# A change to a kernel

A Trainium2 kernel in raw Bass. Each change is traced through the code before it is run; then its result is given, and at the end why.

## The inputs

From the reference program:

~~~python
D_MODEL = 1024
BATCH = 1
SEQ = 512
DEPTH = 2
HG_HEADS = 4
HG_DIM = 128
HG_WIDTH = HG_HEADS * HG_DIM
HG_CHUNK = 64
NSA_HEADS = 8
NSA_KV_HEADS = 2
NSA_GROUP = NSA_HEADS // NSA_KV_HEADS
NSA_DIM = 64
NSA_WIDTH = NSA_HEADS * NSA_DIM
NSA_KV_WIDTH = NSA_KV_HEADS * NSA_DIM
CMP_LEN = 32
CMP_STRIDE = 16
CMP_HIDDEN = 256
SLC_LEN = 64
SLC_TOP = 16
SLC_QBLOCK = 32
WINDOW = 512
SWA_QBLOCK = 128
N_BRANCH = 3
MIX_WIDTH = HG_WIDTH + NSA_WIDTH
D_FF = ((8 * D_MODEL + 3 * 256 - 1) // (3 * 256)) * 256
ROPE_THETA = 10000.0
RMS_EPS = 1e-6
NEG = -1e30
FORCED_SCORE = 1e9
IN_SPLITS = (HG_WIDTH, HG_WIDTH, HG_WIDTH, HG_WIDTH, NSA_WIDTH,
             NSA_KV_WIDTH, NSA_KV_WIDTH, NSA_KV_WIDTH, NSA_KV_WIDTH, NSA_KV_WIDTH, NSA_KV_WIDTH,
             NSA_HEADS * N_BRANCH)
IN_WIDTH = sum(IN_SPLITS)
IN_SPLIT_POINTS = tuple(int(v) for v in np.cumsum(IN_SPLITS)[:-1])
DEPTH_2 = 1
HEAD_DIM = 64
FOX_HEADS = 8
FOX_WIDTH = FOX_HEADS * HEAD_DIM
DIFF_HEADS = 4
def setup_inputs(seed=0):
    out = dict(first_inputs(seed))
    for name, value in second_inputs(seed + 1).items():
        if name != "x":
            out[name + "_2"] = value
    return out
def setup_inputs(seed=0):
    import zlib
    import numpy as np
    out = dict(_drawn_inputs(seed))
    spreads = {}
    factors = {'hg_lb_logits': 5.621,
     'q_gain': 4.261,
     'k_gain': 4.115,
     'cmp_pe_k': 3.168,
     'g_mix_2': 3.455,
     'b_fgate_2': 4.58,
     'lambda_q2_2': 3.255,
     'lambda_k2_2': 8.0,
     'g_diff_sub_2': 7.875,
     'g_cross_2': 8.0,
     'g_mem_2': 8.0,
     'g_ffn_2': 2.915,
     'b_group_2': 8.0,
     'b_expert_2': 8.0,
     'g_final_2': 2.757}
    for name, (base, spread) in spreads.items():
        noise = np.random.default_rng([zlib.crc32(name.encode()), seed]).standard_normal(out[name].shape)
        drawn = base * np.exp(spread * noise) if base else spread * noise
        out[name] = __import__('jax').numpy.asarray(drawn.astype(out[name].dtype))
    for name, factor in factors.items():
        out[name] = (out[name] * factor).astype(out[name].dtype)
    return out
~~~

## The kernel

This version passes the check below. Parts that the changes do not touch are left out, as marked.

~~~python
from contextlib import ExitStack
import numpy as np
import concourse.bass as bass
from concourse import mybir
F32 = mybir.dt.float32
F32R = mybir.dt.float32r
BF16 = mybir.dt.bfloat16
I32 = mybir.dt.int32
ALU = mybir.AluOpType
ACT = mybir.ActivationFunctionType
AX = mybir.AxisListType
P = 128
T = 512
D = 1024
KO = D // P
QT = T // P
# ... lines 17 to 22 left out
MEM = 256
# ... lines 24 to 54 left out
EV = dict(
# ... lines 56 to 62 left out
    f=4, ln=4, kd=4, kqexp=4, ediff=4, eexp=4, e=4, gram=16, at=16, qk=4,
# ... lines 64 to 67 left out
    ket=3, kec=3, osum=4, oc=4, ds=3, s=3,
# ... lines 69 to 75 left out
def build(nc, ring_w, xT_in, cols_in, misc_in, tabs_in, masks_in, par_in, sel_in, pos_in, memT_in, gfin_in,
          w_gate, w_up, w_down, hm_dram, y_dram, out):
    ctx = ExitStack()
    with ctx:
        def sb(name, shape, dt=F32):
            return ctx.enter_context(nc.sbuf_tensor(name, shape, dt))
        PS = ctx.enter_context(nc.psum_tensor("PS", [P, 8, 512], F32))
# ... lines 83 to 101 left out
        mats = sb("mats", [P, 5 * P + 1])
# ... lines 103 to 108 left out
        ones_d, ones_h, ones_64, rotm, ident = (mats[:, i * P:i * P + P] for i in range(5))
        valid0 = mats[:, 5 * P:5 * P + 1]
# ... lines 111 to 150 left out
        sqe = at_(0, KO, T)
# ... lines 152 to 155 left out
        msq = at_(16384, KO, MEM)
        merged = sga[:, 0:8, :]
        weight = dict(G=(arena[:, 8192:12288], arena[:, 0:4096]), U=(arena[:, 12288:16384], arena[:, 4096:8192]),
                      D=(arena[:, 16384:20480], xraw[:, KO * T:]))
# ... lines 160 to 168 left out
        memn = sb("memn", [P, KO, MEM])
# ... lines 170 to 186 left out
        PT8 = [sq2[:, u // 2, MEM * (u % 2):MEM * (u % 2) + MEM] for u in range(4)]
        Pr6 = (rrs[:, 0, :], rrs[:, 1, :], lnb, ftmp[:, 0, :], ftmp[:, 1, :], qgn[:, 0, :])
        Pr6c = Pr6[:4] + (ftmp[:, 1, 0:MEM], ftmp[:, 1, MEM:2 * MEM])
# ... lines 190 to 200 left out
        sems = {k: ctx.enter_context(nc.semaphore(k)) for k in EV}
# ... lines 202 to 216 left out
        ckT = ekb[:, 1, :].rearrange("p (a b) -> p a b", b=MEM)
        cvt = ekb[:, 2, :].rearrange("p (a b) -> p a b", b=MEM)
# ... lines 219 to 277 left out
        def nth(name, l, n):
            return l * EV[name] + (n + CREDIT.get(name, 0))
        NSA_BANKS = (0, 1, 7)
        NSA_QT = 18
        def nsa_items():
            items = []
            for qt in range(QT):
                q = slice(qt * P, qt * P + P)
                n = P * (qt + 1)
                bank = 5 + (qt + 1) % 2
                for br in range(2):
                    for h in (0, 4, 1, 5, 2, 6, 3, 7):
# ... lines 290 to 292 left out
                        pv = [(PS[64 * g:64 * g + 64, bank, P * j:P * j + P],
# ... lines 294 to 297 left out
                    for g in range(2):
# ... lines 299 to 302 left out
                        pv = [(PS[64 * g:64 * g + 64, bank, P * j:P * j + P], VC[:, g, j, :], 0) for j in range(4)]
# ... lines 304 to 332 left out
        def cross_pairs(m0, turn, scaled):
            pairs = []
            for m in range(8):
                qt, i = m // 2, m % 2
                its = []
                for c in range(2):
                    half = slice(64 * c, 64 * c + 64)
                    its.append(dict(k=2 * (m0 + m) + c, sc=[(0, MEM, cqT[half, i, qt * P:qt * P + P], ckT[half, i, :])]))
                pairs.append(dict(m=m0 + m, qt=qt, n=MEM, nb=2, fox=True, i=i, its=its,
# ... lines 342 to 347 left out
        TURN_PAIR = [p["m"] for p in BL2 + CROSS for _ in p["turns"]]
# ... lines 349 to 369 left out
        done = slice(0, (QT - 1) * P)
        y_mix = [(fq if j < 4 else dq)[:, j % 4, done] for j in range(8)]
# ... lines 372 to 374 left out
        def _(sp):
# ... lines 376 to 379 left out
            sp.dma_start(mats[:, :], tabs_in[:, 2 * T:2 * T + 5 * P + 1]).then_inc(s_mats, 16)
# ... lines 381 to 450 left out
        def _(pool):
            def split(base, t, second=None):
                pool.wait_ge(slot[t % RING], base * (16 // RING) + 16 * (t // RING + 1))
                hi = whi[:, t % 2, :] if second is None else second
                if second is None:
# ... lines 456 to 480 left out
            with pool.Fori(0, DEPTH) as l:
                base = l * T_LAYER
                for t in range(T_FFI):
                    for j, at in enumerate(DECAYED_AT):
                        if at == t:
# ... lines 486 to 559 left out
        def _(act_e):
# ... lines 561 to 565 left out
            def norm_rstd(l, n, hn, m, mem=False, sqe=sqe):
                ln_exp_tables()
                w = MEM if mem else T
                for c in range(KO):
                    if hn is not None:
                        act_e.wait_ge(sems["h"], nth("h", l, 8 * hn + c + 1 - 8))
                    if not mem:
                        nc.scalar.activation(sqe[:, c, :], xT[:, c, :], ACT.Square).then_inc(sems["sq"], 1)
# ... lines 574 to 578 left out
                if m is not None:
# ... lines 580 to 625 left out
            def step(l, kind, i):
# ... lines 627 to 706 left out
                elif kind == "ket":
                    act_e.wait_ge(sems["ket"], nth("ket", l, i + 1))
                    nc.scalar.activation(keT[:, i, :, :], PS[:, 5 - i % 2, :].rearrange("p (a b) -> p a b", b=P),
                                         ACT.Identity).then_inc(sems["kec"], 1)
# ... lines 711 to 741 left out
            def step2(kind, i):
                l = DEPTH
                if kind == "norm":
                    norm_rstd(l, *NORMS2[i], mem=i == 1, sqe=xn if i == 3 else sqe)
# ... lines 746 to 802 left out
            def attend_nsa(l):
                ln_exp_tables()
                for s in range(len(NSA) + NSA_V + 1):
# ... lines 806 to 830 left out
                    if qt is not None:
# ... lines 832 to 851 left out
            def attend_block2(l):
                ln_exp_tables()
                for m in range(len(BL2) + B2_V):
# ... lines 855 to 865 left out
                    for c in late_chunks(m):
# ... lines 867 to 870 left out
                        nc.scalar.activation(xh[:, c, done], y_mix[c], ACT.Identity).then_inc(sems["yh"], 1)
# ... lines 872 to 890 left out
                    if len(BL2) <= m < len(BL2) + 2:
                        i = 32 + m - len(BL2)
                        act_e.wait_ge(sems["tile"], nth("tile", l, tile2_of(i) + 1))
                        nc.scalar.activation(ckT[:, i - 32, :], PS[:, (2, 7)[i % 2], 0:MEM], ACT.Identity
# ... lines 895 to 898 left out
                for st in range(2):
                    nc.scalar.activation(cvt[:, st, :], PS[:, (2, 7)[st], 0:MEM], ACT.Identity).then_inc(sems["cv"], 1)
# ... lines 901 to 956 left out
            def y_a(i, u, bank=5):
                act_e.wait_ge(MS["useD"], lin(i, u, 2, 2))
                act_e.wait_ge(MS["yd"][(u - 2) % 2], dma_of(i, u - 2))
                nc.scalar.activation(ysb[u % 2][0:TB, 0:T], PS[0:TB, bank, :], ACT.Identity).then_inc(MS["yea"], 1)
# ... lines 961 to 982 left out
        def _(v):
# ... lines 984 to 992 left out
            def stream(l, k, tile, value, buf=None):
                buf = k % 2 if buf is None else buf
# ... lines 995 to 999 left out
            def step(l, kind, i):
# ... lines 1001 to 1052 left out
                elif kind == "gram":
# ... lines 1054 to 1063 left out
                    nc.vector.tensor_copy(AT0[64:P, i, :], AT[64:P, i, :]).then_inc(sems["at"], 1)
                    v.wait_ge(sems["at"], nth("at", l, i + 1))
# ... lines 1066 to 1190 left out
            def step2(kind, i):
                l = DEPTH
                if kind == "norm" and i < 3:
                    n = NORMS2[i][0]
                    v.wait_ge(sems["rstd"], nth("rstd", l, n + 1))
                    for c in range(KO):
                        g = (M_MIX, M_MEM, M_CROSS, M_FFN)[i] + c
                        buf, src, w = (xr, xT, T) if i in (0, 2) else (memn, memn, MEM) if i == 1 else (xn, xT, T)
# ... lines 1199 to 1294 left out
                elif kind == "kouter":
# ... lines 1296 to 1298 left out
                    residual(l, lambda l, c: chunk_done(l, 7 * i, (B_WO + 8, B_CO + 2)[i], c), sums=(l, 2 + i, 1 + i), squares=xn if i else sqe)
            def add_squares(l, n, j, c, sqe=sqe):
                v.wait_ge(sems["sq"], nth("sq", l, 8 * n + c + 1))
                ins = nc.vector.tensor_tensor(sqe[:, 0, :], sqe[:, 0, :], sqe[:, c, :], ALU.add)
# ... lines 1303 to 1317 left out
            def residual(l, done_wait, late=None, sums=None, squares=sqe):
# ... lines 1319 to 1333 left out
            def add_part(l, c, bank):
# ... lines 1335 to 1338 left out
                nc.vector.tensor_tensor(xT[:, c, :], xT[:, c, :], PS[:, bank, :], ALU.add).then_inc(sems["wadd"], 1)
# ... lines 1340 to 1356 left out
            def attend_nsa(l):
                for s in range(len(NSA) + NSA_V + 2):
# ... lines 1359 to 1397 left out
                    if c is not None:
# ... lines 1399 to 1407 left out
                    if qt is not None:
# ... lines 1409 to 1437 left out
            def attend_block2(l):
                for m in range(len(BL2) + B2_V + 1):
# ... lines 1440 to 1463 left out
                    for c in late_chunks(m):
                        v.wait_ge(sems["yh"], nth("yh", l, c + 1))
                        nc.vector.tensor_tensor(xl[:, c, done], y_mix[c], xh[:, c, done], ALU.subtract
# ... lines 1467 to 1546 left out
            _, ovc, incl, ovs, addr = (rt[:, 80 + 32 * j:112 + 32 * j] for j in range(5))
# ... lines 1548 to 1730 left out
                v.wait_ge(MS["th"], lin(i, u, 1, 0))
                tt(hid_tok, sil, PS[TB:P, 3, :], ALU.mult).then_inc(MS["hm"], 1)
            def hidden_turned(i, u):
                v.wait_ge(MS["th"], lin(i, u, 1, 1))
                v.wait_ge(MS["useD"], lin(i, u, 2, -2))
                nc.vector.tensor_copy(hT[u % 2], PS[:, 4, 0:4 * TB].rearrange("p (a b) -> p a b", b=TB)
                                      ).then_inc(MS["hc"], 1)
            def xgt_v(i, u):
                v.wait_ge(MS["xt"], lin(i, u, 1, 1))
                v.wait_ge(MS["gm"], lin(i, u, 2, -2))
                tt(xgT[u % 2], turned_x[:, :, 0:TB], gain8.unsqueeze(2).broadcast_to([P, KO, TB]), ALU.mult
                   ).then_inc(MS["xea"], 1)
            def y_v(i, u, bank=6):
                v.wait_ge(MS["useD"], lin(i, u, 2, 2))
                v.wait_ge(MS["yd"][(u - 2) % 2], dma_of(i, u - 2))
                nc.vector.tensor_copy(ysb[u % 2][0:TB, T:D], PS[TB:2 * TB, bank, :]).then_inc(MS["yev"], 1)
            def moe_v(i, u, prev, next_):
                if prev:
                    hidden_turned(i, u - 1)
                hidden(i, u)
                xgt_v(i, u + 1)
                if not next_:
                    hidden_turned(i, u)
                if prev:
                    y_v(i, u - 1)
            xgt_v(0, 0)
            blocks(v, moe_v, 0, NEXP, late_tables)
            y_v(NEXP // 2 - 1, 1, 3)
            with overflow(v):
                blocks(v, moe_v, NEXP, NEXP + OVB)
                y_v((NEXP + OVB) // 2 - 1, 1, 3)
            def scaled(qt):
                v.wait_ge(MS["fs"], qt + 1)
                nc.vector.scalar_tensor_tensor(out=yg[2 * qt], in0=yg[2 * qt], scalar=small[:, 8 + qt:9 + qt],
                                               in1=gfin, op0=ALU.mult, op1=ALU.mult).then_inc(MS["ff"], 1)
            v.wait_ge(MS["te"], 16)
            v.wait_ge(MS["gf"], 16)
            for qt in range(QT):
                v.wait_ge(MS["yg"][qt], 32)
                y1, y2 = yg[2 * qt], yg[2 * qt + 1]
                nc.vector.scalar_tensor_tensor(out=y1, in0=y1, scalar=wts[:, 0, qt:qt + 1], in1=xtok[:, qt, :],
                                                     op0=ALU.mult, op1=ALU.add).then_inc(v_ch, 1)
                v.wait_ge(v_ch, v_step())
                nc.vector.scalar_tensor_tensor(out=y1, in0=y2, scalar=wts[:, 1, qt:qt + 1], in1=y1,
                                               op0=ALU.mult, op1=ALU.add).then_inc(MS["fa"], 1)
                if qt:
                    scaled(qt - 1)
            scaled(QT - 1)
        @block.tensor
        def _(pe):
            mm = nc.tensor.matmul
            def mm3(out, a, b, start, stop, skip_group_check=False):
# ... lines 1783 to 1788 stand in the diff
                if wait is None:
                    for c in range(KO):
                        ins = mm3(out, weights(t, slice(c * P, c * P + P)), (xh[:, c, :], xl[:, c, :]),
                                  start=(c == 0), stop=(c == 7))
                    return ins
                for c in range(KO):
                    pe.wait_ge(sems["xh"], nth("xh", l, wait + c + 1))
                    for w in weights(t, slice(c * P, c * P + P)):
                        mm(out, w, xh[:, c, :], start=(c == 0 and w.name == whi.name), stop=False)
                for c in range(KO):
                    pe.wait_ge(sems["xn"], nth("xn", l, (wait if wait_low is None else wait_low) + c + 1))
                    ins = mm(out, whi[:, t % 2, c * P:c * P + P], xl[:, c, :], start=False, stop=(c == 7))
                return ins
# ... lines 1802 to 1812 stand in the diff
                        ko = 2 * i + k
                        for st in range(4):
                            ins = mm3(PS[:, 2 + st, :], [x[:, ko, st * P:st * P + P] for x in (xh, xl)],
                                      weights(T_HI + i, slice(k * T, k * T + T)), start=(ko == 0), stop=(ko == 7))
                    ins.then_inc(sems["tile"], 1)
                elif kind == "v":
                    if i == 0:
                        pe.wait_ge(sems["vh"], nth("vh", l, 2))
                    pe.wait_ge(sems["split"], nth("split", l, T_V + i + 1))
                    for k in range(4):
                        ko = 4 * i + k
                        for st in range(4):
                            a = [x[:, ko, st * P:st * P + P] for x in (xh, xl)]
                            b = weights(T_V + i, slice(k * 256, k * 256 + 256))
                            for j, (x, w) in enumerate(((a[0], b[0]), (a[0], b[1]), (a[1], b[0]))):
                                ins = mm(PS[:, 2 + st // 2, 256 * (st % 2):256 * (st % 2) + 256], x, w,
                                         start=(ko == 0 and j == 0 and st % 2 == 0), stop=(ko == 7 and j == 2),
                                         skip_group_check=True)
# ... lines 1831 to 1841 stand in the diff
                        for hb, t in enumerate((first, second)):
                            a, x = (E[:, j + 1, t], E[:, j + 1, t]) if j < LEVELS - 1 else (kT[:, h, t], qT[:, h, t])
                            ins = mm(PS[64 * hb:64 * hb + 64, b, 64 * j:64 * j + 64], a, x, start=True, stop=True)
# ... lines 1845 to 1850 stand in the diff
                        pe.wait_ge(sems["kce"], nth("kce", l, 1))
                    pe.wait_ge(sems["rrstd"], nth("rrstd", l, i))
                    dst = PS[:, 6, 0:n] if i < 6 else PS[:, 5, 256:256 + n]
                    mm(dst, ones_64, sq2[:, i % 2, 0:n], start=True, stop=True).then_inc(sems["stat"], 1)
                elif kind == "rr":
                    n = T if i < 6 else CMP_N
                    pe.wait_ge(sems["qn"], nth("qn", l, i + 1))
                    pe.wait_ge(sems["rope"], nth("rope", l, i))
                    dst = PS[:, 7, 0:n] if i < 6 else PS[:, 5, 384:384 + n]
                    mm(dst, rotm, qnb[:, i % 2, 0:n], start=True, stop=True).then_inc(sems["rot"], 1)
                elif kind == "gatem":
                    pe.wait_ge(sems["evac"], nth("evac", l, 19))
                    for c in range(KO):
                        ins = mm3(PS[:, 0, :], [wsm[:, j, 24 * c:24 * c + P] for j in range(2)],
                                  (xh[:, c, :], xl[:, c, :]), start=(c == 0), stop=(c == 7))
                    ins.then_inc(sems["gatem"], 1)
                elif kind == "gatet":
                    pe.wait_ge(sems["gate"], nth("gate", l, 1))
                    for qt in range(QT):
                        ins = nc.tensor.transpose(PS[:, 0, qt * P:qt * P + P], ftmp[:, 0, qt * P:qt * P + P], ident)
                    ins.then_inc(sems["gatet"], 1)
                elif kind == "cmpt":
                    if i == 0:
                        pe.wait_ge(sems["evac"], nth("evac", l, 20))
                    elif i == 4:
                        pe.wait_ge(sems["gates"], nth("gates", l, 1))
                    kv, q = i // 4, i % 4
                    if q == 0:
                        pe.wait_ge(sems["dbuild"], nth("dbuild", l, kv + 1))
                    pe.wait_ge(sems["split"], nth("split", l, T_CMP + i + 1))
                    for pr in range(4 * q, 4 * q + 4):
                        part, j = pr // 8, pr % 8
                        rhs = DB[:, kv, part, :, :].rearrange("p g (s j) -> p g s j", j=8)[
                            :, :, part:part + CMP_N, j]
                        for hc in range(2):
                            of = 2 * CMP_N * hc
                            w = (pr % 4) * 256 + hc * P
                            ins = mm(PS[:, 1 - kv, of:of + 2 * CMP_N], ring[:, (T_CMP + i) % RING, w:w + P],
# ... lines 1889 to 1894 stand in the diff
                    w2k, w2v = misc[:, 192:320], misc[:, 320:448]
                    for g in range(2):
                        for hc in range(2):
                            ins = mm(PS[64 * g:64 * g + 64, 1, 0:CMP_N], w2k[:, 64 * hc:64 * hc + 64],
                                     hid[:, 0, hc, CMP_N * g:CMP_N * g + CMP_N], start=(hc == 0), stop=(hc == 1))
                    ins.then_inc(sems["kc"], 1)
                    for j in range(4):
                        for g in range(2):
                            for hc in range(2):
                                ins = mm(PS[32 * j:32 * j + CMP_N, 6, P + 64 * g:P + 64 * g + 64],
                                         hid[:, 1, hc, CMP_N * g:CMP_N * g + CMP_N], w2v[:, 64 * hc:64 * hc + 64],
                                         start=(hc == 0), stop=(hc == 1))
                    ins.then_inc(sems["vc"], 1)
                elif kind == "ket":
                    if i == 0:
                        pe.wait_ge(sems["qk"], nth("qk", l, 4))
                        pe.wait_ge(sems["vh"], nth("vh", l, 4))
                    if i == 2:
                        pe.wait_ge(sems["kec"], nth("kec", l, 1))
                    for h in range(4):
                        ins = nc.tensor.transpose(PS[:, 5 - i % 2, h * P:h * P + P], kT[:, h, i * P:i * P + P], ident)
# ... lines 1916 to 1924 stand in the diff
                        pe.wait_ge(sems["oc"], nth("oc", l, i - 1))
                    if i < 3:
                        pe.wait_ge(sems["kec"], nth("kec", l, i + 1))
                        for h in range(4):
                            ins = mm(PS[:, 5, h * P:h * P + P], keT[:, i, h, :], Vh[:, i, h * P:h * P + P],
                                     start=True, stop=True)
                        ins.then_inc(sems["ds"], 1)
                    for h in range(4):
                        ins = mm(PS[:, 6 + i % 2, h * P:h * P + 64], Vh[0:64, i, h * P:h * P + P], AT[0:64, 4 * h + i, :],
                                 start=(h == 0), stop=(i == 0), skip_group_check=True)
                    for h in range(4):
                        o = PS[:, 6 + i % 2, h * P:h * P + P]
                        ins = mm(o[:, 64:P], Vh[:, i, h * P:h * P + P], AT0[:, 4 * h + i, :], start=False, stop=(i == 0),
                                 skip_group_check=True)
                        if i:
                            ins = mm(o, Sst[:, h, :], qT[:, h, i * P:i * P + P], start=False, stop=True,
                                     skip_group_check=True)
                    ins.then_inc(sems["osum"], 1)
                elif kind == "hn":
                    pe.wait_ge(sems["hsq"], nth("hsq", l, i + 1))
                    if i == 0:
                        pe.wait_ge(sems["vn"], nth("vn", l, 2))
                    if i >= 2:
                        pe.wait_ge(sems["hrs"], nth("hrs", l, i - 1))
                    mm(PS[:, 2 + i % 2, :], ones_h, sq2[:, i % 2, :], start=True, stop=True).then_inc(sems["hst"], 1)
                elif kind == "attention":
                    pe.wait_ge(s_tab, 32)
                    pe.wait_ge(sems["s"], nth("s", l, 3))
                    pe.wait_ge(sems["oc"], nth("oc", l, 4))
                    attend_nsa(l)
                elif kind == "wout":
                    for k in range(4):
                        out_part(l, 7, k, 7)
                    pe.wait_ge(sems["pt"], nth("pt", l, EV["pt"]))
                    pe.wait_ge(sems["wadd"], nth("wadd", l, 6))
                    pe.wait_ge(sems["ofree"], nth("ofree", l, 4))
                    for c in range(KO):
                        for j in range(4):
                            mix_part(l, c, j)
                elif kind == "ffn":
                    for u in range(4):
                        pe.wait_ge(sems["split"], nth("split", l, T_FFI + u + 1))
                        feature_major(l, PS[:, u, :], T_FFI + u, 8 if u == 0 else None).then_inc(sems["tile"], 1)
                        if u == 2:
                            pe.wait_ge(sems["sqadd"], nth("sqadd", l, 2))
                            mm(PS[:, 4, :], ones_d, sq8[:, 0, :], start=True, stop=True).then_inc(sems["sqsum"], 1)
                    with pe.Fori(1, FFC // 2) as j:
                        for u in range(4):
                            t = T_FFI + u
                            pe.wait_ge(sems["split"], l * T_LAYER + j * 4 + (t + 1))
                            if u % 2 == 0:
                                pe.wait_ge(sems["act"], l * FFC + j * 2 + (u // 2 + 1))
                            feature_major(l, PS[:, u, :], t, None).then_inc(sems["tile"], 1)
                    kouter(l, T_FFO, T_FFO, 0, True, False, (4, 5, 6, 7))
                    pe.wait_ge(sems["act"], nth("act", l, FFC - 1))
                    kouter(l, None, T_FFO, 0, True, False, (0, 1))
                    pe.wait_ge(sems["act"], nth("act", l, FFC))
                    kouter(l, None, T_FFO, 0, True, False, (2, 3)).then_inc(sems["tile"], 1)
                    with pe.Fori(0, 4) as j:
                        for u in range(4):
                            t = T_FFO + 1 + u
                            pe.wait_ge(sems["split"], l * T_LAYER + j * 4 + (t + 1))
                            pe.wait_ge(sems["xs"], l * EV["xs"] + j * 4 + (2 + u))
                            kouter(l, None, t, 1 + u, False, False)
# ... lines 1989 to 1995 stand in the diff
                    if i == 1:
                        pe.wait_ge(sems["act_once"], ONCE["fls"])
                        pe.wait_ge(sems["sq"], nth("sq", l, 16))
                        for c in range(KO):
# ... lines 2000 to 2008 stand in the diff
                                  ).then_inc(sems["tile"], 1)
                elif kind == "flog":
                    for c in range(KO):
                        ins = mm3(PS[:, 6, :], [wsm[:, j, 8 * c:8 * c + P] for j in range(2)],
                                  (xh[:, c, :], xl[:, c, :]), start=(c == 0), stop=(c == 7))
                    ins.then_inc(sems["fl"], 1)
                elif kind == "tok":
                    t0, nt, _, sem = TOK2[i]
                    if i == 1:
                        pe.wait_ge(sems["fv"], nth("fv", 0, 4))
                    for q in range(nt):
                        pe.wait_ge(sems["split"], nth("split", l, t0 + q + 1))
                        for k in range(2):
                            ko = 2 * q + k
                            for st in range(4):
                                toks, of = slice(st * P, st * P + P), slice(k * T, k * T + T)
                                ins = mm3(PS[:, 2 + st, :], (xh[:, ko, toks], xl[:, ko, toks]), weights(t0 + q, of),
                                          start=(ko == 0), stop=(ko == 7))
                        ins.then_inc(sems["tile"], 1)
                elif kind == "rr":
                    pe.wait_ge(sems["evac"], nth("evac", l, 8 + i + 1))
                    pe.wait_ge(sems["rope"], nth("rope", l, i))
                    mm(PS[:, 7, :], rotm, qnb[:, i % 2, :], start=True, stop=True).then_inc(sems["rot"], 1)
                elif kind == "attention":
                    pe.wait_ge(sems["evac"], nth("evac", l, 16))
                    pe.wait_ge(sems["dv"], nth("dv", 0, 4))
                    attend_block2(l)
                elif kind == "cross":
                    pe.wait_ge(sems["evac"], nth("evac", l, 36))
                    attend_cross(l)
                elif kind == "merge":
                    pe.wait_ge(sems["yl"], 10)
                    for c in range(8):
                        if c == 1:
                            pe.wait_ge(sems["cv"], nth("cv", 0, 2))
                        pe.wait_ge(sems["split"], nth("split", l, B_AB + c + 1))
                        if c >= 2:
                            pe.wait_ge(sems["mrg"], nth("mrg", 0, c - 1))
                        b = 2 * (c % 2)
                        for k in range(8):
                            ins = mm3(PS[:, b + k // 4, :], weights(B_AB + c, slice(k * P, k * P + P)),
                                      (xh[:, k, :], xl[:, k, :]), start=(k % 4 == 0), stop=(k % 4 == 3))
                        ins.then_inc(sems["tile"], 1)
                elif kind == "kouter":
                    if i == 0:
                        kouter(l, B_WO, B_WO, 0, True, False, (4, 5, 6, 7))
                        pe.wait_ge(sems["mrg"], nth("mrg", 0, 7))
                        kouter(l, None, B_WO, 0, True, False, (0, 1))
                        pe.wait_ge(sems["mrg"], nth("mrg", 0, 8))
                        kouter(l, None, B_WO, 0, True, False, (2, 3)).then_inc(sems["tile"], 1)
                        for k in range(1, 6):
                            kouter(l, B_WO + k, B_WO + k, k, False, False)
                        kouter_pair(l, B_WO + 6, 6, False, whi_last)
# ... lines 2062 to 2068 stand in the diff
                    pe.wait_ge(sems["sq"], nth("sq", l, 8 * n + c + 1))
                    ins = mm(PS[:, 0, :], ones_d, sqe[:, c, :], start=False, stop=(c == 7))
                ins.then_inc(sems["sqsum"], 1)
            def kouter_pair(l, t, k, first, second, buf=None, streamed=True):
                buf = k % 2 if buf is None else buf
                halves = ((whi[:, t % 2, :], t, buf), (second, t + 1, 1 - buf))
                for j, c in PAIR:
                    hi, w, b = halves[j]
                    if c == 0:
                        pe.wait_ge(sems["split"], nth("split", l, w + 1))
                        if streamed:
                            pe.wait_ge(sems["xs"], nth("xs", l, k + j + 1))
                    of = slice(c * P, c * P + P)
                    ins = mm3(PS[:, c, :], (hi[:, of], wlo[:, w % RING, of]), (xs[:, b, 0, :], xs[:, b, 1, :]),
                              start=first and j == 0, stop=j == 1)
                    if c == 7:
                        ins.then_inc(sems["tile"], 1)
                    elif j:
                        ins.then_inc(sems["res"], 1)
            def kouter(l, wait_t, t, k, first, last, chunks=range(8), buf=None):
                if wait_t is not None:
                    pe.wait_ge(sems["split"], nth("split", l, wait_t + 1))
                    pe.wait_ge(sems["xs"], nth("xs", l, k + 1))
                buf = k % 2 if buf is None else buf
                for c in chunks:
                    ins = mm3(PS[:, c, :], weights(t, slice(c * P, c * P + P)), (xs[:, buf, 0, :], xs[:, buf, 1, :]),
                              start=first, stop=bool(last))
                    if len(chunks) < 8:
                        continue
                    if c == 7:
                        ins.then_inc(sems["tile"], 1)
                return ins
            def scores(l, pr, bank_of, nb):
                its = pr["its"]
                if pr["m"] >= nb // 2:
                    pe.wait_ge(sems["p"], nth("p", l, 2 * pr["m"] + 2 - nb))
                for it in its:
                    lo, hi, lhsT, rhs = it["sc"][0]
                    ins = mm(PS[:, bank_of(it["k"]), lo:hi], lhsT, rhs, start=True, stop=(len(it["sc"]) == 1),
                             skip_group_check=True)
                    if len(it["sc"]) == 1:
                        ins.then_inc(sems["sc"], 1)
                for it in its:
                    for j, (lo, hi, lhsT, rhs) in enumerate(it["sc"][1:]):
                        ins = mm(PS[:, bank_of(it["k"]), lo:hi], lhsT, rhs, start=False, stop=(j == len(it["sc"]) - 2),
                                 skip_group_check=True)
                        if j == len(it["sc"]) - 2:
                            ins.then_inc(sems["sc"], 1)
            def nsa_scores(l, it):
                k = it["k"]
                if k < 8 and k % 2 == 0:
                    pe.wait_ge(sems["ql"], nth("ql", l, k // 2 + 1))
                if k in (0, 10):
# ... lines 2122 to 2198 left out
            def products(l, pr, values, bank, PT):
                i, nb = pr["i"], pr["nb"]
                pe.wait_ge(sems["pt"], nth("pt", l, pr["turns"][-1] + 1))
                for kb in range(nb):
                    for j, t in enumerate(pr["turns"]):
                        if pr["fox"]:
                            o = PS[64 * j:64 * j + 64, bank, P * i:P * i + P]
                            w = values[:, kb, P * i + 64 * j:P * i + 64 * j + 64]
                        else:
                            o, w = PS[:, bank, P * i:P * i + P], values[:, kb, P * i:P * i + P]
# ... lines 2209 to 2211 left out
            def mem_keys(l, i):
# ... lines 2213 to 2217 left out
                for c in range(KO):
                    ins = mm(PS[:, (2, 7)[i % 2], 0:MEM], ring[:, t % RING, c * P:c * P + P], memn[:, c, :],
                             start=(c == 0), stop=(c == 7))
                ins.then_inc(sems["tile"], 1)
            def mem_values(l, q):
                pe.wait_ge(sems["split"], nth("split", l, B_CV + q + 1))
                pe.wait_ge(sems["evac"], nth("evac", l, 34))
                for k in range(4):
                    ko = 4 * q + k
                    for st in range(2):
                        ins = mm(PS[:, (2, 7)[st], 0:MEM], memn[:, ko, st * P:st * P + P],
                                 ring[:, (B_CV + q) % RING, k * MEM:k * MEM + MEM], start=(ko == 0), stop=(ko == 7))
# ... lines 2230 to 2274 left out
            def out_part(l, c, k, bank):
                t = T_WO + c // 2
                if k == 0:
                    pe.wait_ge(sems["split"], nth("split", l, t + 1))
                    if bank == 2 and c:
# ... lines 2280 to 2283 left out
                ins = mm3(PS[:, bank, :], weights(t, slice(of, of + P)), (woh[k], wol[k]), start=(k == 0),
# ... lines 2285 to 2299 left out
            mean_square(0, 0, 1)
# ... lines 2301 to 2323 left out
            mean_square(DEPTH, 3, 3, xn)
# ... lines 2325 to 2364 left out
            def turn_x(i, u):
                pe.wait_ge(MS["xg"][u % 2], dma_of(i, u))
                pe.wait_ge(MS["xea"], lin(i, u, 1, 0))
                for c in range(KO):
                    ins = nc.tensor.transpose(PS[:, c // 4, (c % 4) * P:(c % 4) * P + P],
                                              xg[u % 2][:, c * P:c * P + P], ident)
                ins.then_inc(MS["xt"], 1)
            def gate_up(i, u):
                pe.wait_ge(MS["xea"], lin(i, u, 1, 1))
                pe.wait_ge(MS["hm"], lin(i, u, 1, 0))
                for h in range(2):
                    pe.wait_ge(MS["wG"][2 * (u % 2) + h], (i + u // 2) * 16 + 16)
                    pe.wait_ge(MS["wU"][2 * (u % 2) + h], (i + u // 2) * 16 + 16)
                    for c in range(4 * h, 4 * h + 4):
                        of = slice(T * c, T * c + T)
                        mm(PS[0:TB, 2, :], xgT[u % 2][:, c, :], weight["G"][u % 2][:, of], start=(c == 0), stop=(c == 7))
                        ins = mm(PS[TB:P, 3, :], xgT[u % 2][:, c, :], weight["U"][u % 2][:, of], start=(c == 0),
                                 stop=(c == 7))
                    ins.then_inc(MS["gm"], 1)
            def turn_h(i, u):
                pe.wait_ge(MS["hm"], lin(i, u, 1, 1))
                pe.wait_ge(MS["hc"], lin(i, u, 1, 0))
                for c in range(4):
                    ins = mm(PS[:, 4, c * TB:c * TB + TB], hid_tok[:, c * P:c * P + P], ident[TB:P, TB:P],
                             start=True, stop=True)
                ins.then_inc(MS["th"], 1)
            def down(i, u, quarters=range(4), bank=5):
                pe.wait_ge(MS["hc"], lin(i, u, 1, 1))
                if bank == 5:
                    pe.wait_ge(MS["yea"], lin(i, u, 1, 0))
                    pe.wait_ge(MS["yev"], lin(i, u, 1, 0))
                first = isinstance(i, int) and i == u == 0
                for k in quarters:
                    if first:
                        pe.wait_ge(MS["wS"][k // 2], 16)
                    else:
                        pe.wait_ge(MS["wD"][2 * (u % 2) + k // 2], (i + u // 2) * 16 + 16 * (u % 2))
                    w = first_down[k // 2][:, 1024 * (k % 2):1024 * (k % 2) + 1024] if first else (
                        weight["D"][u % 2][:, 1024 * k:1024 * k + 1024])
                    for j in range(2):
                        ins = mm(PS[TB * j:TB * j + TB, bank + j, :], hT[u % 2][:, k, :], w[:, T * j:T * j + T],
                                 start=(k == 0), stop=(k == 3))
                    if k % 2:
                        ins.then_inc(MS["useD"], 1)
            def moe_p(i, u, prev, next_):
                if prev:
                    turn_h(i, u - 1)
                gate_up(i, u)
                turn_x(i, u + 1)
                if prev and next_:
                    down(i, u - 1)
                elif prev:
                    down(i, u - 1, range(2))
# ... lines 2418 to 2423 stand in the diff
                pe.wait_ge(MS["yea"], lin(NEXP // 2 - 1, 1, 1, 1))
                pe.wait_ge(MS["yev"], lin(NEXP // 2 - 1, 1, 1, 1))
                blocks(pe, moe_p, NEXP, NEXP + OVB)
def tile_of(t):
    return t
def steps(text):
    return [(w.rstrip("0123456789"), int(w[len(w.rstrip("0123456789")):])) for w in text.split()]
PE_STEPS = steps(
    "norm0 feat0 feat1 feat2 feat3 feat4 feat5 feat6 feat7 feat8 gram0 gram1 feat9 gram2 gram3 feat10 "
    "feat11 feat12 rs0 gram4 gram5 feat13 gram6 gram7 feat14 feat15 rs1 rs2 rr0 feat16 gram8 gram9 rr1 rs3 "
    "gram10 gram11 feat17 rr2 feat18 feat19 gatem0 gram12 rr3 gram13 rs4 gram14 gram15 rs5 hi0 rr4 hi1 hi2 "
    "hi3 rr5 v0 v1 ket0 ket1 cmpt0 ket2 cmpt1 state0 gatet0 cmpt2 state1 cmpt3 state2 cmpt4 state3 cmpt5 hn0 cmpt6 "
    "hn1 hn2 cmpt7 hn3 cmpo0 attention0 wout0 norm1 ffn0")
ACT_STEPS = steps(
    "norm0 feat0 gate_h0 feat1 feat2 feat3 decay0 feat4 feat5 feat6 gate_h1 gate_h2 gate_h3 feat7 feat8 "
    "feat9 scan0 decay1 feat10 scan1 feat11 feat12 rs0 scan2 feat13 decay2 feat14 rs1 rs2 feat15 feat16 "
    "rs3 decay3 feat17 feat18 scan3 feat19 gatem0 rs4 rs5 qs0 qs1 qs2 hi3 v1 ket0 ket1 ket2 ks0 state0 gatet0 qs3 "
    "state1 ks1 state2 state3 hn0 hn1 cmph0 hn2 hn3 cmph1 cmpo0 attention0 norm1 ffn0")
DVE_STEPS = steps(
    "norm0 gate_h0 gate_h1 scan0 decay0 scan1 gate_h2 gate_h3 gram0 gram1 decay1 gram2 gram3 qk0 gram4 "
    "vczero0 gram5 scan2 decay2 gram6 rs0 gram7 rs1 qk1 scan3 rr0 rs2 gram8 gram9 rr1 decay3 rr2 rs3 "
    "gram10 gram11 gram12 gram13 gram14 gram15 rs4 rr3 qk2 qk3 rs5 rr4 dbuild0 dbuild1 rr5 ql0 ql1 ql2 "
    "state0 state1 kl0 state2 ql3 kl1 hn0 hn1 hn2 hn3 attention0 wout0 norm1 ffn0")
def tile2_of(f):
    return f if f < 8 else f + 4 if f < 16 else f + 8 if f < 34 else B_CQ + f - 34
NORMS2 = [(0, 0, 0), (1, None, None), (2, 1, 1), (3, 2, None)]
TOK2 = [(B_FV, 4, "fv", "fv"), (B_DV, 4, "dv", "dv")]
STEPS2 = (
    [("norm", 0), ("feat", 0), ("feat", 1), ("lam", 0), ("angles", 0)] + [("feat", i) for i in range(2, 7)]
    + [("trig", 0), ("feat", 7), ("flog", 0), ("tok", 0)]
    + [("feat", 8), ("msq", 0), ("feat", 9), ("rr", 0), ("feat", 10), ("rr", 1), ("feat", 11), ("norm", 1), ("rr", 2)]
    + [x for i in range(12, 16) for x in (("feat", i), ("rr", i - 9))] + [("tok", 1), ("rr", 7)]
    + [("attention", 0), ("merge", 0), ("kouter", 0), ("norm", 2), ("feat", 34), ("feat", 35), ("cross", 0),
       ("kouter", 1), ("norm", 3)])
PAIR = [(0, 0), (0, 1)] + [x for c in range(2, 8) for x in ((0, c), (1, c - 2))] + [(1, 6), (1, 7)]
PARAMS2_AT = 204
DECAYED_AT = [7, 9, 13, 13, 17, 17, 20, 20]
A_CH = 2 + ROPES + 4
V_FIRST = 4
V_CH = 126 + V_FIRST
def lhs_tile(w):
    return w.reshape(KO, P, -1).transpose(1, 0, 2)
def ring_tiles(a):
    out = np.zeros((NTILES, P, 1024), np.float32)
    for l in range(DEPTH):
        w, base = a["w_in"][l], l * T_LAYER
        hq, hf, hi, hg, nq, kc, vc, ks, vs, kw, vw = (w[:, o:o + n] for o, n in (
            (0, 512), (512, 512), (1024, 512), (1536, 512), (2048, 512), (2560, 128), (2688, 128), (2816, 128),
            (2944, 128), (3072, 128), (3200, 128)))
        for i in range(4):
            for t, x in ((T_HF, hf), (T_HQ, hq), (T_HG, hg)):
                out[base + t + i] = lhs_tile(x[:, i * P:i * P + P]).reshape(P, -1)
# ... lines 2476 to 2495 left out
def block2_tiles(a, out):
    w = a["w_in_2"][0]
    base = DEPTH * T_LAYER
    fq, fk, fv, _, dq, dk, dv, ga, gb = (w[:, o:o + n] for o, n in (
# ... lines 2500 to 2560 left out
def constants():
# ... lines 2562 to 2574 left out
    mats = [np.full((P, P), 1.0 / D), np.full((P, P), 1.0 / P), ones_64, rot, np.eye(P), valid]
# ... lines 2576 to 2582 left out
    tabs = np.concatenate([np.cos(ang), np.sin(ang)] + mats, 1).astype(np.float32)
# ... lines 2584 to 2596 left out
def kernel(**inputs):
# ... lines 2598 to 2602 left out
    arrays = {
# ... lines 2604 to 2616 left out
        "memT_in": np.ascontiguousarray(a["mem_2"][0].T.reshape(KO, P, MEM).transpose(1, 0, 2)),
# ... lines 2618 to 2626 left out
~~~

## The check

Each version is built for the chip and then run in the instruction-level simulator with its race detector on. The run must end, and the outputs must be finite and agree with the reference within bounds. A version can fail by a data race, a semaphore race, a deadlock, NaN or inf, wrong values, a read of memory that it has not written, or a refusal by the build. The simulator fills memory that was never written with NaN and refuses most reads of bytes that still belong to an earlier tile. The race detector takes semaphore waits and drains, with what follows from them, as order. Queue order serves between TensorE's matmuls and transposes, except in the row-tile case below; on another engine it does not order a compute instruction's write after an earlier compute instruction's read, whatever the distance. It also counts as data races, when nothing orders them, two engines on one PSUM bank and 32-partition quadrant, reads included; two matmuls from different row tiles of one tiling mode into one bank and quadrant; and two Pool instructions in which different Q7 cores both read or both write the same 16 partitions, the cores being counted from each operand's start partition. A wait on an engine's compute instruction covers its earlier compute instructions. Most reads of SBUF or PSUM bytes last written under another tensor's name are refused, padding included.

## Change 1, to the kernel above

~~~diff
--- before.py
+++ after.py
@@ -1783,6 +1783,9 @@
                 mm(out, a[0], b[0], start=start, stop=False, skip_group_check=skip_group_check)
                 mm(out, a[0], b[1], start=False, stop=False, skip_group_check=skip_group_check)
                 return mm(out, a[1], b[0], start=False, stop=stop, skip_group_check=skip_group_check)
+            def keep_warm(n, bank):
+                for _ in range(n):
+                    mm(PS[:, bank, 0:MEM], ones_d, mats[:, 0:MEM], start=True, stop=True)
             def weights(t, cols):
                 return whi[:, t % 2, cols], wlo[:, t % RING, cols]
             def feature_major(l, out, t, wait, wait_low=None):
@@ -1802,11 +1805,18 @@
             def step(l, kind, i):
                 if kind == "feat":
                     t = tile_of(i)
+                    if i in (0, 8):
+                        keep_warm(6, 3)
+                    elif i == 13:
+                        keep_warm(3, 7)
+                    elif i == 17:
+                        keep_warm(3, 2)
                     pe.wait_ge(sems["split"], nth("split", l, t + 1))
                     pe.wait_ge(sems["evac"], nth("evac", l, i - 1))
                     feature_major(l, PS[:, i % 2, :], t, 0 if i == 0 else None).then_inc(sems["tile"], 1)
                 elif kind == "hi":
                     if i == 0:
+                        keep_warm(4, 2)
                         pe.wait_ge(sems["at"], nth("at", l, 16))
                     pe.wait_ge(sems["split"], nth("split", l, T_HI + i + 1))
                     for k in range(2):
@@ -1831,11 +1841,12 @@
                     ins.then_inc(sems["tile"], 1)
                 elif kind == "gram":
                     h, c = i // 4, i % 4
-                    if c == 0:
-                        pe.wait_ge(sems["e"], nth("e", l, h + 1))
                     if i >= 4:
                         pe.wait_ge(sems["at"], nth("at", l, i - 3))
                     b = 2 + i % 4
+                    if c == 0:
+                        keep_warm((0, 2, 4, 0)[h], b)
+                        pe.wait_ge(sems["e"], nth("e", l, h + 1))
                     first, second = (slice(c * P + 64 * hb, c * P + 64 * hb + 64) for hb in range(2))
                     mm(PS[0:64, b, GRAM:GRAM + 64], E[:, 0, first], E[:, 0, second], start=True, stop=True)
                     for j in range(LEVELS):
@@ -1845,6 +1856,8 @@
                     ins.then_inc(sems["gram"], 1)
                 elif kind == "rs":
                     n = T if i < 6 else CMP_N
+                    if i in (0, 2):
+                        keep_warm(3, 7)
                     if i < 6:
                         pe.wait_ge(sems["evac"], nth("evac", l, 12 + i + 1))
                     else:
@@ -1889,6 +1902,7 @@
                                      rhs, start=(pr == 0 and hc == 0), stop=(pr == 15), skip_group_check=True)
                     ins.then_inc(sems["tile"], 1)
                 elif kind == "cmpo":
+                    keep_warm(6, 4)
                     pe.wait_ge(sems["hid"], nth("hid", l, 2))
                     pe.wait_ge(sems["params"], nth("params", l, 2))
                     pe.wait_ge(sems["oc"], nth("oc", l, 3))
@@ -1916,9 +1930,10 @@
                     ins.then_inc(sems["ket"], 1)
                 elif kind == "state":
                     if i == 0:
-                        pe.wait_ge(sems["kec"], nth("kec", l, 3))
                         pe.wait_ge(sems["rope"], nth("rope", l, 6))
                         pe.wait_ge(sems["rrstd"], nth("rrstd", l, 6))
+                        keep_warm(2, 7)
+                        pe.wait_ge(sems["kec"], nth("kec", l, 3))
                     if i >= 1:
                         pe.wait_ge(sems["s"], nth("s", l, i))
                     if i >= 2:
@@ -1989,7 +2004,7 @@
                     for k in range(17, FFC - 2):
                         kouter(l, T_FFO + k, T_FFO + k, k, False, False)
                     kouter_pair(l, T_FFO + FFC - 2, FFC - 2, False, whi_last)
-                    mean_square(l + 1, 0, 1)
+                    mean_square(l + 1, 0, 1, done=nth("h", l, 9))
             def step2(kind, i):
                 l = DEPTH
                 if kind == "norm":
@@ -2000,9 +2015,11 @@
                             ins = mm(PS[:, 6, 0:MEM], ones_d, msq[:, c, :], start=(c == 0), stop=(c == 7))
                         ins.then_inc(sems["sqsum"], 1)
                     elif i == 2:
-                        mean_square(l, i, i)
+                        mean_square(l, i, i, done=nth("h", l, 1))
                 elif kind == "feat":
                     t = tile2_of(i)
+                    if i in (0, 34):
+                        keep_warm(6, 3)
                     pe.wait_ge(sems["split"], nth("split", l, t + 1))
                     pe.wait_ge(sems["evac"], nth("evac", l, i - 1))
                     feature_major(l, PS[:, i % 2, :], t, {0: 0, 34: 8}.get(i), {0: 0, 34: 16}.get(i)
@@ -2062,7 +2079,10 @@
                     else:
                         pe.wait_ge(sems["ofree"], nth("ofree", l, 8))
                         kouter_pair(l, B_CO, 8, True, whi_last, streamed=False)
-            def mean_square(l, n, j, sqe=sqe):
+            def mean_square(l, n, j, sqe=sqe, done=None):
+                if done is not None:
+                    pe.wait_ge(sems["h"], done)
+                    keep_warm(6, 0)
                 pe.wait_ge(sems["sqadd"], nth("sqadd", l, j))
                 mm(PS[:, 0, :], ones_d, sqe[:, 0, :], start=True, stop=False)
                 for c in (6, 7):
@@ -2418,6 +2438,7 @@
                     turn_h(i, u)
                     down(i, u - 1, range(2, 4))
                     down(i, u, bank=2)
+            keep_warm(10, 3)
             turn_x(0, 0)
             blocks(pe, moe_p, 0, NEXP, late_rows)
             with overflow(pe):
~~~

### Trace

1. Hunks in order.
 - `keep_warm(n, bank)`: n matmuls into `PS[:, bank, 0:256]`, reading `ones_d` and `mats[:, 0:MEM]`.
 - `feat`: bank 3 (i = 0, 8), bank 7 (i = 13), bank 2 (i = 17), each ahead of the waits on `split` and `evac`.
 - `hi`: bank 2, ahead of `at >= 16`.
 - `gram`: the `at` wait moves ahead of the `e` wait, with the warm-up between them into bank b.
 - `rs`: bank 7 (i = 0, 2).
 - `cmpo`: bank 4.
 - `state`: bank 7, after `rope` and `rrstd`, with the `kec` wait moved below.
 - `mean_square`: optional `done` on `h`, then bank 0.
 - `step2` feat (i = 0, 34): bank 3.
 - Before `turn_x(0, 0)`: bank 3.

2. Operands. `ones_d` is columns 0 to 127 of `mats`, and 0:256 covers `ones_d` and `ones_h`. One DMA fills all 641 columns. The first warm-up follows `mean_square(0, 0, 1)`, which already reads `ones_d`. The output is 256 fp32, half a bank. The operands are legal and written.

3. What a warm-up requires. It writes PSUM on all 128 partitions from TensorE. The Trainium skill's PSUM page states that a TensorE write and a VectorE or ScalarE read of one bank and quadrant at the same time is a collision, whichever bytes are touched. So every earlier reader of that bank must be ordered before it by a wait that TensorE has already passed.

4. `mean_square` with `done`. ScalarE's `norm_rstd` waits `nth("h", l, 8*hn + c + 1 - 8)`. For the next layer's norm with hn = 0, chunk 0 is the ninth `h` of layer l, so `nth("h", l, 9)` is chunk 0 of the ffn residual. In block 2, hn = 1 gives c + 1, so 1 is chunk 0. TensorE has already issued the last `kouter_pair`, so the residual can run and no cycle forms. Bank 0 belongs to chunk 0; the body of `residual` is left out, but `h` is what releases xT's chunk. Nothing printed goes wrong here.

5. `feat0`, bank 3. Could the residual still be reading it? `mean_square` ends with TensorE waiting for `sq` of chunks 6 and 7, which ScalarE raises after `h` of those chunks. A wait covers VectorE's earlier instructions, so chunk 3 has been read. The same holds for step2 feat 0 and 34. `feat8` comes before `gram0`, with only banks 0 and 1 used in between, so bank 3 is idle.

6. `gram`. For i = 4, b = 2 and `at >= 1` releases gram0's bank. For i = 8, b = 2 and `at >= 5` releases gram4's. The warm-up stands after that wait. The swap of two waits on TensorE needs no new producer order. Closed.

7. Bank 7 places. Order: `feat12 rs0 gram4 gram5 feat13 gram6 gram7 feat14 feat15 rs1 rs2 rr0`. Bank 7 is written by `rr` for i < 6, and rr0 comes after rs2, so at rs0, feat13 and rs2 the bank is idle since the previous residual. At `state0`, `rope >= 6` covers VectorE's reads of all six rotations. Closed.

8. `cmpo`, bank 4. ket1 wrote bank 4 (5 - 1) and ScalarE copied it, raising `kec` to 2. state0 waited `kec >= 3`, ahead of cmpo0. hn uses 2 and 3, state uses 5, 6 and 7. Closed.

9. `feat17`, bank 2. Grams use `b = 2 + i % 4`, so gram8 lies in bank 2, gram9 in 3, gram10 in 4, gram11 in 5. TensorE order: `gram8 gram9 rr1 rs3 gram10 gram11 feat17 rr2`. Which wait before feat17 shows that gram8 was read? gram11 waits `at >= 11 - 3 = 8`, which is gram7. Release of gram8 is `at >= 9`, first awaited by gram12, later. rr1 waits `qn >= 2` and `rope >= 1`; VectorE's order is `gram7 rs1 qk1 scan3 rr0 rs2 gram8`, so rr0 is still ahead of gram8. rs3 waits `evac >= 16` and `rrstd >= 3`, both on ScalarE's side. `evac >= 16` (feat15) could carry a VectorE wait in left-out lines, but a two-deep buffer would point to `qn >= 2`, again before gram8. No printed line orders VectorE's gram8 read ahead of this write.

10. `hi0`, bank 2, tests the same question. gram12 lies in bank 2 (12 % 4 = 0). TensorE order: `gram12 rr3 gram13 rs4 gram14 gram15 rs5 hi0`. gram13, 14 and 15 wait `at` for 10, 11 and 12; 12 is gram11. gram12's release is `at >= 13`. The old code had `at >= 16` first in hi0; now `keep_warm(4, 2)` stands above it.

11. Does another wait supply it? VectorE's order is `rr2 rs3 gram10 gram11 gram12 gram13 gram14 gram15 rs4 rr3`. rr3 needs `qn >= 4` (rs3) and `rope >= 3` (rr2), both before gram10. rs4 and rs5 need `evac` 17 and 18 and `rrstd` 4 and 5, raised by ScalarE; double-buffered inputs would rest at most on `qn` 3 and 4, again before gram10. Nothing printed reaches gram12. VectorE may still be reading bank 2 for gram12 when four 256-column writes land.

12. Consequence. All quadrants are written, so the access overlaps gram12's read in bank and quadrant, and columns 0 to 255 may replace gram values not yet read. TensorE never waits on a later value first, so no hang precedes this. On timing alone the read may have finished, but between two engines the detector takes only waits and drains, with what follows from them, as order.

13. The last warm-up, bank 3 before `turn_x(0, 0)`: the lines on bank 3's readers just before it are left out, so nothing is claimed.

14. Forecast. Semaphore increments are unchanged and the added waits have producers, so hang and semaphore race are unlikely. The `hi0` warm-up, and likely the `feat17` one, write bank 2 ahead of the `at` wait that releases it. A data race on a PSUM bank is expected in layer 0.

Verdict before the run: it fails with a data race (chance of passing: 12 in 100).

### Result

The version failed with a data race.

~~~text
PsumBankConflict: PSUM bank conflict (core 0): PE WRITE(PS) and the earlier DVE READ(PS) both use PSUM bank 2, partitions 0-31, and nothing orders them: the earlier instruction is DVE instruction #152 and engine PE is only synchronized with DVE instructions through #149.
Prior Instruction I-4137 : DVE TensorCopy out=[dt.float32@arena_set+15360:[[20480, 64], [1, 64]]] in=[dt.float32@PS_set+1472:[[4096, 64], [1, 64]]] 
Current Instruction I-7798 :  PE Matmult out=[dt.float32@PS_set+1024:[[4096, 128], [1, 256]]] in=[dt.float32@mats_set:[[641, 128], [1, 256]], dt.float32@mats_set:[[641, 128], [1, 128]]] start_tensor_calc=True stop_tensor_calc=True tile_size=(128, 128) tile_position=(0, 0) 
~~~

## Trying a fix

Steps 9 to 11 found it: PE's write at PS+1024 is a bank 2 warm-up, DVE #152 reads bank 2 at 1472, and PE's waits reach only #149. `hi0` needs `at >= 16` first; `feat17` can use bank 1, which rs3's `evac` wait, count 16, already released.

~~~diff
--- before.py
+++ after.py
@@ -1811,5 +1811,5 @@
                         keep_warm(3, 7)
                     elif i == 17:
-                        keep_warm(3, 2)
+                        keep_warm(3, 1)
                     pe.wait_ge(sems["split"], nth("split", l, t + 1))
                     pe.wait_ge(sems["evac"], nth("evac", l, i - 1))
@@ -1817,6 +1817,6 @@
                 elif kind == "hi":
                     if i == 0:
+                        pe.wait_ge(sems["at"], nth("at", l, 16))
                         keep_warm(4, 2)
-                        pe.wait_ge(sems["at"], nth("at", l, 16))
                     pe.wait_ge(sems["split"], nth("split", l, T_HI + i + 1))
                     for k in range(2):
~~~

Bank 1 was last written by feat15, and rs3 waits for the same `evac` count that feat17 uses before overwriting it. In `hi0` the warm-up now follows the release of every gram. No semaphore count changes and no wait is added, so a new deadlock is unlikely. The main remaining risk is the bank 3 warm-up before `turn_x(0, 0)`, whose earlier readers stand in left-out lines and could have been hidden by this fault. Chance of passing: 77 in 100.

The patched version passed the check.

The pass shows that the check refuses nothing outside the two bank 2 writes. The message reports only one of them, no run tested either hunk alone, so the runs do not show that both raced, and the patched version was not run on a chip. The patch cures the fault and keeps every warm-up. It gives up the `hi0` warm-up's overlap with the wait for the last grams. The warm-up itself does not need `at` 16: bank 2 needs only `at` 13, which releases gram12, and waiting for that count ahead of the warm-up would keep part of the overlap.

## Why change 1 failed

The deciding rule is the check's, and the Trainium skill's PSUM page gives it for the chip: two engines on one bank and quadrant collide even at disjoint columns. Before the change, `at` 16 stood ahead of the first bank 2 write in `hi`, and gram12's own wait for `at` 9 released gram8. On a chip an actual overlap raises an error and can corrupt the read; not run.

The trace in hindsight. The forecast was right. Step 9 found the likely site of the message, and steps 10 and 11 found a second write that no printed wait orders after its bank's last read. The message names neither step, and `feat17` is the likelier because it is issued earlier.

Steps 9 and 11 guess at left-out `evac` producers ("a two-deep buffer would point to"); the message supports the guess for whichever site it reports. Steps 4, 7 and 13 also rest on left-out lines: the residual body, where `rope` is raised, and bank 3's readers. The patched version leaves those warm-ups as they were and passed, so these doubts close for the simulator.

To carry over. When filler matmuls are placed ahead of an existing wait, find the last accesses by other engines to the target PSUM bank in the quadrants that the matmul writes, and check that the waits already passed by TensorE cover them, even if the columns differ.
